# A change to a kernel

A Trainium2 kernel in raw Bass. Each change is traced through the code before it is run; then its result is given, and at the end why.

## The inputs

From the reference program:

~~~python
D_MODEL = 1024
BATCH = 1
SEQ = 256
DEPTH = 1
GRID_W = 64
HEAD_DIM = 64
N_Q_HEADS = 8
N_KV_HEADS = 2
Q_PER_KV = N_Q_HEADS // N_KV_HEADS
ATTN_WIDTH = N_Q_HEADS * HEAD_DIM
KV_WIDTH = N_KV_HEADS * HEAD_DIM
ROPE_THETA = 10000.0
Q_BLOCK = 128
HYENA_WIDTH = D_MODEL // 2
HYENA_ORDER = 2
SHORT_CONV = 3
FILTER_EMB = 33
FILTER_HIDDEN = 64
FAST_DECAY_PCT = 0.3
SLOW_DECAY_PCT = 1.5
DECAY_TARGET = 1e-2
N_BRANCHES = 2
IN_COLS = 3 * HYENA_WIDTH + ATTN_WIDTH + 2 * KV_WIDTH + N_BRANCHES * D_MODEL
N_EXPERTS = 32
TOP_K = 4
D_FF = D_MODEL
SWIGLU_LIMIT = 7.0
SWIGLU_ALPHA = 1.702
MOE_BLOCK = 256
EPS = 1e-6
kernel_name = "hybrid_hyena_gqa_axialrope_moe_encoder"
_drawn_inputs = setup_inputs
def setup_inputs(seed: int = 0) -> dict:
    key = jax.random.key(seed)
    ks = jax.random.split(key, 32)
    f32 = jnp.float32
    def nrm(k, shape, scale):
        return jax.random.normal(k, shape, f32) * scale
    Dp = DEPTH
    return {
        "x": jax.random.normal(ks[0], (BATCH, SEQ, D_MODEL), f32),
        "norm1_g": 1.0 + nrm(ks[1], (Dp, D_MODEL), 0.02),
        "w_in": nrm(ks[2], (Dp, D_MODEL, IN_COLS), D_MODEL ** -0.5),
        "conv_w": nrm(ks[3], (Dp, SHORT_CONV, 3 * HYENA_WIDTH), SHORT_CONV ** -0.5),
        "conv_b": nrm(ks[4], (Dp, 3 * HYENA_WIDTH), 0.02),
        "filt_w1": nrm(ks[5], (Dp, FILTER_EMB, FILTER_HIDDEN), FILTER_EMB ** -0.5),
        "filt_b1": nrm(ks[6], (Dp, FILTER_HIDDEN), 0.1),
        "filt_freq1": 1.0 + nrm(ks[7], (Dp, FILTER_HIDDEN), 0.05),
        "filt_w2": nrm(ks[8], (Dp, FILTER_HIDDEN, FILTER_HIDDEN), FILTER_HIDDEN ** -0.5),
        "filt_b2": nrm(ks[9], (Dp, FILTER_HIDDEN), 0.1),
        "filt_freq2": 1.0 + nrm(ks[10], (Dp, FILTER_HIDDEN), 0.05),
        "filt_w3": nrm(ks[11], (Dp, FILTER_HIDDEN, HYENA_ORDER * 2 * HYENA_WIDTH), FILTER_HIDDEN ** -0.5),
        "filt_b3": nrm(ks[12], (Dp, HYENA_ORDER * 2 * HYENA_WIDTH), 0.02),
        "hyena_d": nrm(ks[13], (Dp, HYENA_ORDER, HYENA_WIDTH), 0.5),
        "q_norm_g": 1.0 + nrm(ks[14], (Dp, HEAD_DIM), 0.02),
        "k_norm_g": 1.0 + nrm(ks[15], (Dp, HEAD_DIM), 0.02),
        "w_hyena_up": nrm(ks[16], (Dp, HYENA_WIDTH, D_MODEL), HYENA_WIDTH ** -0.5),
        "w_attn_up": nrm(ks[17], (Dp, ATTN_WIDTH, D_MODEL), ATTN_WIDTH ** -0.5),
        "w_out": nrm(ks[18], (Dp, D_MODEL, D_MODEL), D_MODEL ** -0.5),
        "norm2_g": 1.0 + nrm(ks[19], (Dp, D_MODEL), 0.02),
        "router_w": nrm(ks[20], (Dp, D_MODEL, N_EXPERTS), D_MODEL ** -0.5),
        "router_b": nrm(ks[21], (Dp, N_EXPERTS), 0.01),
        "expert_w1": nrm(ks[22], (Dp, N_EXPERTS, D_MODEL, 2 * D_FF), D_MODEL ** -0.5),
        "expert_b1": nrm(ks[23], (Dp, N_EXPERTS, 2 * D_FF), 0.02),
        "expert_w2": nrm(ks[24], (Dp, N_EXPERTS, D_FF, D_MODEL), D_FF ** -0.5),
        "expert_b2": nrm(ks[25], (Dp, N_EXPERTS, D_MODEL), 0.02),
    }
def setup_inputs(seed=0):
    import zlib
    import numpy as np
    out = dict(_drawn_inputs(seed))
    spreads = {}
    factors = {'conv_b': 3.158,
     'filt_freq1': 3.629,
     'filt_freq2': 12.937,
     'filt_b3': 13.785,
     'q_norm_g': 4.266,
     'k_norm_g': 4.262,
     'expert_b1': 5.161,
     'expert_b2': 5.931}
    for name, (base, spread) in spreads.items():
        noise = np.random.default_rng([zlib.crc32(name.encode()), seed]).standard_normal(out[name].shape)
        drawn = base * np.exp(spread * noise) if base else spread * noise
        out[name] = __import__('jax').numpy.asarray(drawn.astype(out[name].dtype))
    for name, factor in factors.items():
        out[name] = (out[name] * factor).astype(out[name].dtype)
    return out
~~~

## The kernel

This version passes the check below. Parts that the changes do not touch are left out, as marked.

~~~python
from contextlib import ExitStack
import numpy as np
import concourse.bass as bass
from concourse import mybir
from concourse.alu_op_type import AluOpType as ALU
# ... lines 6 to 11 stand in the diff
ds = bass.ds
P = 128
T = 256
TT = T // P
D = 1024
KD = D // P
HW = 512
NH, NKV, HD = 8, 2, 64
QPK = NH // NKV
NE, TOPK = 32, 4
FF = 1024
EPS = 1e-6
LIMIT, ALPHA = 7.0, 1.702
FEMB, FHID = 33, 64
NDFT = 2 * T - 1
SLOTS = 64
SLOT = 2048
NSLOT = 16
CHUNKS = 12
# ... lines 31 to 37 left out
C_ID, C_TRI, C_IOTA, C_WK = 0, 128, 256, 512
C_COS, C_SIN, C_IOL, C_E, C_BASE, C_ID4, C_ONE, C_IOE = 514, 578, 642, 674, 675, 676, 708, 836
C_FEAT = 868
C_COLS = C_FEAT + T
def tables():
# ... lines 43 to 60 left out
    c[:, C_ID4:C_ID4 + NE] = np.tile(np.eye(NE), (P // NE, 1))
# ... lines 62 to 73 left out
    feats = np.concatenate([t, np.cos(a), -np.sin(a)], -1).astype(f32)
# ... lines 75 to 97 left out
BANK = {g: n % 8 for n, g in enumerate(GROUPS)}
BANK |= {"wo00": 0, "wo01": 1, "wo10": 2, "th00": 4, "th01": 5, "wo11": 3, "th10": 6, "th11": 7,
# ... lines 100 to 108 stand in the diff
                 expert_b2, c_tab, c_dft, c_decay, out):
    with ExitStack() as ctx:
        def sb(name, shape, dt=F32):
            return ctx.enter_context(nc.sbuf_tensor(name, shape, dt))
# ... lines 113 to 120 stand in the diff
        b1p = sb("b1p", [P, 2 * FF], BF16)
# ... lines 122 to 131 left out
        over = sb("over", [P, 1], BF16)
# ... lines 133 to 135 left out
        rbias = sb("rbias", [P, 1])
# ... lines 137 to 141 left out
        def ringw(slot, off, n, parts=P):
            return ring[0:parts, slot * SLOT + off:slot * SLOT + off + n]
        def sh(off, n, parts=P):
            return shared[0:parts, off:off + n]
        tri16, ones16, eb16 = c16[:, 0:P], c16[:, P:2 * P], c16[:, 2 * P:2 * P + 2]
        ident = tab[:, C_ID:C_ID + P]
# ... lines 148 to 163 left out
        b1raw = ringw(3, 0, 2048, 96)
# ... lines 165 to 167 left out
        feats = ring[0:FEMB, m7:m7 + 256]
# ... lines 169 to 173 left out
        rows = ring[0:48, m7 + 1792:m7 + 1920]
        frow = ring[0:4, m7 + 1280:m7 + 1280 + FHID]
        fvec = ring[0:FHID, m7 + 1968:m7 + 1972]
# ... lines 177 to 183 left out
        fw1 = ring[0:FEMB, m8_ + 3584:m8_ + 3584 + 64]
        fw2 = ring[0:FHID, m8_ + 3648:m8_ + 3648 + 64]
        qkg = ring[:, m8_ + 3712:m8_ + 3840]
        farg = ring[0:FHID, m8_ + 3840:m8_ + 4096]
        kf = sh(0, 4096).rearrange("p (o r k n) -> p o r k n", o=2, r=2, k=2)
# ... lines 189 to 195 stand in the diff
        fsum = sh(8192, 2048).rearrange("p (t o n) -> p t o n", t=2, o=2)
        absf = sh(0, 4096).rearrange("p (t o d n) -> p t o d n", t=2, o=2, d=2)
# ... lines 198 to 221 left out
        lgT = dft[:, 768:1024]
# ... lines 223 to 233 stand in the diff
        x_std = sem("x_std")
# ... lines 235 to 252 left out
        b1_ready, b2_ready = sem("b1_parts_ready"), sem("b2_parts_ready")
# ... lines 254 to 267 left out
        pads_ready = sem("pads_ready")
# ... lines 269 to 279 left out
        def wait_filled(eng, g):
            eng.wait_ge(filled[BANK[g]], NTH[g])
        def wait_drained(eng, g):
# ... lines 283 to 291 stand in the diff
                return src.rearrange("o p n -> (o p) n")
            m = part - 8
            src = expert_w2[0, ds(e, 1), 2 * P * m:2 * P * (m + 1), :]
            return src.rearrange("o (k p) n -> p (o k) n", k=2)
        def slot_dst(slot, part):
            dst = ring[:, slot * SLOT:(slot + 1) * SLOT]
            return dst if part < 8 else dst.rearrange("p (k n) -> p k n", k=2)
        def take_parts(eng, t):
            eng.wait_ge(hi_ready, t + 1)
            eng.tensor_tensor(resid[t], hn[:, t, :], parts[:, 0, t, :], ALU.subtract).then_inc(res_ready[t], 1)
            if t == 0:
                third_part(eng, t)
        def third_part(eng, t):
# ... lines 305 to 310 stand in the diff
        def _(sp):
# ... lines 312 to 349 stand in the diff
                    for g in range(NKV):
                        sp.dma_start(dst[HD * g:HD * g + HD, :].rearrange("p (j n) -> p j n", j=QPK),
                                     w_attn_up[0, g * QPK * HD:(g + 1) * QPK * HD, :]
                                     .rearrange("(j c) n -> c j n", c=HD)).then_inc(done, 16)
                else:
                    h = int(name[2])
                    sp.dma_start(dst.rearrange("p (k n) -> p k n", k=4),
                                 w_out[0, 512 * h:512 * h + 512, :].rearrange("(k p) n -> p k n", p=P)).then_inc(done, 16)
            def first(c):
                sp.dma_start(slot_dst(c, c % CHUNKS), chunk_src(c // CHUNKS, c % CHUNKS)).then_inc(ld[c], 16)
            def wait_used(e, before, part):
                if part == 7:
                    sp.wait_ge(h_full, e + 1)
                elif part == 11:
# ... lines 364 to 400 stand in the diff
                    n = c + NSLOT
# ... lines 402 to 404 left out
            for n in range((TURNS - 1) * GROUP * CHUNKS + NSLOT, NCH):
                e, part = divmod(n - NSLOT, CHUNKS)
                wait_used(e, 10 * e, part)
# ... lines 408 to 423 left out
        def _(pe):
            def begin(g):
                if NTH[g] > 1:
                    pe.wait_ge(drained[BANK[g]], NTH[g] - 1)
# ... lines 428 to 440 stand in the diff
                    bk = begin(f"uT{i}")
# ... lines 442 to 446 left out
            pe.wait_ge(in_name["rows"], 32)
            bk = begin("vec")
            end(pe.transpose(bk[:, 0:48], rows, ident[0:48, 0:48]), "vec")
            pe.wait_ge(in_name["fvec"], 64)
            bk = begin("fv")
            end(pe.transpose(bk[0:FHID, 0:4], frow, ident[0:4, 0:4]), "fv")
            pe.wait_ge(in_name["feats"], 16)
# ... lines 454 to 481 stand in the diff
            pe.wait_ge(in_name["b3"], 16)
            for t in range(2):
                for c in range(4):
                    g = f"h{t}{c}"
# ... lines 486 to 505 stand in the diff
                end(pe.matmul(bk, ones, habs[:, o, :], start=True, stop=True), f"nrm{o}")
            pe.wait_ge(pm_ready, 8)
            pe.wait_ge(in_name["dft"], 16)
            for o in range(2):
                for k in range(2):
                    for r in range(2):
                        g = f"kf{o}{r}{k}"
                        bk = begin(g)
                        for t in range(2):
# ... lines 515 to 521 stand in the diff
                for t in range(2):
                    bk = begin(groups[t])
# ... lines 524 to 540 left out
            for t in range(2):
# ... lines 542 to 544 left out
                end(mm, f"tq{t}")
            bk = begin("tk")
# ... lines 547 to 553 stand in the diff
                for n, (r, k) in enumerate([(r, k) for k in range(2) for r in range(2)]):
# ... lines 555 to 559 left out
            for t in range(2):
                for j in range(4):
                    g = f"sc{t}{j}"
                    bk = begin(g)
                    for h in range(2):
# ... lines 565 to 572 stand in the diff
            def turn_probs(j, h):
# ... lines 574 to 592 left out
            for j in range(4):
                if j + 1 < 4:
# ... lines 595 to 602 stand in the diff
                for n, (r, k) in enumerate([(r, k) for k in range(2) for r in range(2)]):
# ... lines 604 to 610 stand in the diff
                        for k in range(4):
# ... lines 612 to 614 left out
                            mm = pe.matmul(bk[:, s * T:(s + 1) * T], w[:, k, m * P:(m + 1) * P], src[k],
                                           start=(k == 0), stop=(k == 3))
# ... lines 617 to 623 stand in the diff
                for k in range(KD):
# ... lines 625 to 817 left out
        def _(act):
            act.wait_ge(dve_step, 2)
            act.activation(mark[:, 4:5], mark[:, 5:6], ACT.Sqrt)
            for t in range(2):
                act.wait_ge(in_x[t], 16)
# ... lines 823 to 828 stand in the diff
            act.dma_start(dft[:], c_dft).then_inc(in_name["dft"], 16)
            for o in range(2):
# ... lines 831 to 841 stand in the diff
                wait_drained(act, "vec")
                wait_filled(act, f"z{i}")
                act.activation(zz[i], ps[:, BANK[f"z{i}"], 0:T], ACT.Identity,
                               bias=vecT[:, 36 + i:37 + i], scale=vecT[:, 12 + i:13 + i]).then_inc(z_scaled, 1)
# ... lines 846 to 868 stand in the diff
                drains(act.copy(dst, ps[:, BANK[g], :]), g)
            act.wait_ge(qz_zero, 1)
            for t in range(2):
# ... lines 872 to 875 left out
                drains(act.copy(qz[HD:P, QPK:NH, t * P:(t + 1) * P], src[HD:P]), g)
            wait_filled(act, "tk")
# ... lines 878 to 883 stand in the diff
                    act.wait_ge(mx_ready, 4 * t + j + 1)
                    for h in range(2):
# ... lines 886 to 896 stand in the diff
                    wait_filled(act, g)
                    drains(act.copy(ptb[2 * (j % 2) + h].rearrange("p s t -> p (s t)"), ps[:, BANK[g], :]), g)
            take_probs(0)
            take_probs(1)
            for j in range(4):
                wait_filled(act, f"pv{j}")
# ... lines 903 to 909 stand in the diff
# ... lines 910 to 915 left out
                if t == 0:
                    act.copy(parts[:, 0, t, :], hn[:, t, :]).then_inc(hi_ready, 1)
# ... lines 918 to 959 left out
        def _(v):
# ... lines 961 to 984 left out
            v.tensor_scalar(stat[:, 2:4], stat[:, 0:2], 1.0 / D, EPS, ALU.mult, ALU.add).then_inc(x_var, 1)
            v.wait_ge(x_std, 1)
            link(v.reciprocal(stat[:, 6:8], stat[:, 4:6]))
            v.wait_ge(in_name["g1b"], 16)
# ... lines 989 to 1003 stand in the diff
                link(v.scalar_tensor_tensor(zz[i][:, 1:T], zp[:, 0:T - 1], vecT[:, i:i + 1], zz[i][:, 1:T], ALU.mult, ALU.add))
                drains(v.scalar_tensor_tensor(zz[i][:, 0:T - 1], zp[:, 1:T], vecT[:, 24 + i:25 + i], zz[i][:, 0:T - 1],
                                              ALU.mult, ALU.add), f"z{i}")
# ... lines 1007 to 1014 stand in the diff
                    g = f"h{t}{c}"
                    wait_filled(v, g)
                    drains(v.tensor_tensor(hk[:, t, c // 2, c % 2, :], ps[:, BANK[g], :], decay[:, t, :], ALU.mult), g)
# ... lines 1018 to 1023 stand in the diff
            v.tensor_tensor(habs, habs, absf[:, 1, :, 1, :], ALU.add).then_inc(habs_ready, 1)
            v.wait_ge(in_name["qkg"], 32)
# ... lines 1026 to 1028 left out
            for t in range(2):
                for a in range(2):
                    g = qkg[:, 64 * a:64 * a + 64].rearrange("p (i two) -> p two i", two=2)
                    scale = HD ** -0.5 if a == 0 else 1.0
                    for n, (eo, trig) in enumerate(((0, cs), (1, sn), (0, sn), (1, cs))):
                        ins = v.scalar_tensor_tensor(rope[:, t, 4 * a + n, :], g[:, eo, :], scale, trig[t], ALU.mult, ALU.mult)
            link(ins)
            v.wait_ge(qk_sq, 4)
            for t in range(2):
                link(v.tensor_reduce(stat[:, 8 + 10 * t:18 + 10 * t], sq[t].rearrange("p (h c) -> p h c", c=HD), AX.X, ALU.add))
            v.tensor_scalar(stat[:, 8:28], stat[:, 8:28], 1.0 / HD, EPS, ALU.mult, ALU.add).then_inc(qk_var, 1)
            v.wait_ge(qk_std, 1)
            link(v.reciprocal(stat[:, 8:28], stat[:, 28:48]))
            for t in range(2):
                rs = stat[:, 8 + 10 * t:18 + 10 * t].unsqueeze(2)
                drains(v.tensor_tensor(qn[t][:, 0:NH, :], ps[:, BANK[f"q{t}"], :].rearrange("p (h c) -> p h c", c=HD),
# ... lines 1045 to 1048 left out
            def rotate(src, heads, tables, dst):
                x0, x1 = src[:, :, 0::2], src[:, :, 1::2]
# ... lines 1051 to 1056 left out
                out_ = dst.rearrange("p (j g c) -> p g j c", g=NKV, j=per)
                link(v.tensor_tensor(out_[:, :, :, 0::2], view[0], view[1], ALU.subtract))
                v.tensor_tensor(out_[:, :, :, 1::2], view[2], view[3], ALU.add).then_inc(qk_ready, 1)
                done[0] += 1
                v.wait_ge(qk_ready, done[0])
            done = [0]
            for o in range(2):
                wait_filled(v, f"nrm{o}")
                drains(v.reciprocal(rinv[:, o, :], ps[:, BANK[f"nrm{o}"], :]), f"nrm{o}")
            v.wait_ge(in_name["dbc"], 32)
# ... lines 1067 to 1079 left out
            for t in range(2):
# ... lines 1081 to 1086 stand in the diff
                    yr, ys = (ps[:, BANK[f"{prefix}{r}{k}"], :] for r in range(2))
# ... lines 1088 to 1091 left out
                    drains(v.tensor_tensor(prod[:, 2, :], yr, ks, ALU.mult), f"{prefix}0{k}")
                    wait_filled(v, f"{prefix}1{k}")
                    link(v.tensor_tensor(prod[:, 1, :], ys, ks, ALU.mult))
                    drains(v.tensor_tensor(prod[:, 3, :], ys, kr_, ALU.mult), f"{prefix}1{k}")
                    v.tensor_tensor(spec[:, 0, k, :], prod[:, 0, :], prod[:, 1, :], ALU.subtract).then_inc(spec_ready, 1)
# ... lines 1097 to 1099 left out
            wait_drained(v, "kf111")
# ... lines 1101 to 1106 stand in the diff
                drains(v.tensor_tensor(vT[:, t, :], ps[:, BANK[f"ia{t}"], :], x1T[:, t, :], ALU.mult), f"ia{t}")
# ... lines 1108 to 1115 left out
            for n in range(8):
# ... lines 1117 to 1119 left out
                                ALU.max, negate=True).then_inc(mx_ready, 1)
# ... lines 1121 to 1127 stand in the diff
                drains(v.tensor_tensor(x2z[i], ps[:, BANK[g], 0:T], x2z[i], ALU.mult), g)
            for i in range(4):
                g = f"uh{i}"
                wait_filled(v, g)
                wait_drained(v, f"gh{i}")
                drains(v.tensor_tensor(mT[:, 2 * i:2 * i + 2, :], ps[:, BANK[g], :].rearrange("p (m t) -> p m t", m=2),
# ... lines 1134 to 1142 left out
            for t in range(2):
                for w in range(2):
                    g = f"wo{t}{w}"
                    part = xh[:, t, w * 512:(w + 1) * 512]
# ... lines 1147 to 1267 left out
            for t in range(2):
                for w in range(2):
# ... lines 1270 to 1273 left out
                    part = xh[:, t, w * 512:(w + 1) * 512]
                    v.tensor_tensor(part, ps[:, 2 * t + w, :], part, ALU.add).then_inc(out_ready, 1)
        @block.gpsimd
        def _(pool):
# ... lines 1278 to 1280 left out
            count = [0]
# ... lines 1282 to 1284 left out
            def split(out_, raw, done):
                step(pool.memset(out_[96:P, :], 0.0))
                step(pool.tensor_copy(out_[0:96, :], raw))
                step(pool.tensor_tensor(raw, raw, out_[0:96, :], ALU.subtract))
                step(pool.tensor_copy(out_[32:64, :], raw[32:64, :]))
# ... lines 1290 to 1295 stand in the diff
                    f, b = hk[:, t, o, 0, :], hk[:, t, o, 1, :]
                    pool.tensor_tensor(fsum[:, t, o, :], f, b, ALU.add).then_inc(pm_ready, 1)
# ... lines 1298 to 1305 stand in the diff
_INS = ["x", "norm1_g", "w_in", "conv_w", "conv_b", "filt_w1", "filt_b1", "filt_freq1", "filt_w2",
# ... lines 1307 to 1326 left out
~~~

## The check

Each version is built for the chip and then run in the instruction-level simulator with its race detector on. The run must end, and the outputs must be finite and agree with the reference within bounds. A version can fail by a data race, a semaphore race, a deadlock, NaN or inf, wrong values, a read of memory that it has not written, or a refusal by the build. The simulator fills memory that was never written with NaN and refuses most reads of bytes that still belong to an earlier tile.

## Change 1, to the kernel above

~~~diff
--- before.py
+++ after.py
@@ -6,6 +6,7 @@
 ACT = mybir.ActivationFunctionType
 AX = mybir.AxisListType
 F32 = mybir.dt.float32
+F32R = mybir.dt.float32r
 BF16 = mybir.dt.bfloat16
 I32 = mybir.dt.int32
 U32 = mybir.dt.uint32
@@ -100,9 +101,12 @@
          "lg": 4, "lt": 5, "rk": 6, "lp": 5, "ls": 4}
 ORDER = list(BANK)
 NTH = {g: sum(BANK[x] == BANK[g] for x in ORDER[:n + 1]) for n, g in enumerate(ORDER)}
-LOADS = ["v", "q", "kv", "x1", "x2", "gh0", "gh1", "ga0", "ga1", "hu", "au", "wo0", "wo1"]
-LAST_USE = ["z3", "q1", "kv1", "z7", "z11", "gh1", "gh3", "ga1", "ga3", "uh3", "ua3", "wo11", "wo11"]
-PAIR_SLOT = [14, 10, 12]
+UNITS = [("v0", "z1"), ("v1", "z3"), ("q0", "q0"), ("q1", "q1"), ("kv", "kv1"), ("x10", "z5"), ("x11", "z7"),
+         ("x20", "z9"), ("x21", "z11")] + [(f"gh{i}", f"gh{i}") for i in range(4)] + [(f"ga{i}", f"ga{i}") for i in range(4)]
+UNIT = {name: n for n, (name, _) in enumerate(UNITS)}
+UNIT_RAW, UNIT_HI, U_LO = (10, 11, 12), (13, 14), 15
+U_HI = 10240
+WIDE = {"hu": 8, "au": 4, "wo0": 10, "wo1": 12}
 def hybrid_block(nc, x, norm1_g, w_in, conv_w, conv_b, filt_w1, filt_b1, filt_freq1, filt_w2,
                  filt_b2, filt_freq2, filt_w3, filt_b3, hyena_d, q_norm_g, k_norm_g, w_hyena_up,
                  w_attn_up, w_out, norm2_g, router_w, router_b, expert_w1, expert_b1, expert_w2,
@@ -113,8 +117,12 @@
         def sem(name):
             return ctx.enter_context(nc.semaphore(name))
         ps = ctx.enter_context(nc.psum_tensor("ps", [P, 8, 512], F32))
+        ring_at = -(-nc.sbuf_base // 32) * 32
         ring = sb("ring", [P, NSLOT * SLOT])
+        shared_at = -(-nc.sbuf_base // 32) * 32
         shared = sb("shared", [P, 14336])
+        ringr = nc.alloc_sbuf_tensor_at("ring_parts", [P, 6 * SLOT], F32R, offset=ring_at + 10 * SLOT * 4)
+        uparts = nc.alloc_sbuf_tensor_at("u_parts", [P, 2048], F32R, offset=shared_at + U_HI * 4)
         xh = sb("xh", [P, TT, D])
         tab = sb("tab", [P, C_FEAT])
         dft = sb("dft", [P, 4 * T])
@@ -189,7 +197,8 @@
         ghy = sh(4096, 2048).rearrange("p (m t) -> p m t", m=8)
         gat = sh(6144, 2048).rearrange("p (m t) -> p m t", m=8)
         mT = sh(8192, 2048).rearrange("p (m t) -> p m t", m=8)
-        uT = sh(10240, 2048).rearrange("p (k t) -> p k t", k=8)
+        uhi = uparts[:].rearrange("p (k t) -> p k t", k=8)
+        ulo = ringr[:, (U_LO - 10) * SLOT:(U_LO - 9) * SLOT].rearrange("p (k t) -> p k t", k=8)
         x2z = zz[8:12]
         yat = sh(13312, 1024).rearrange("p (j t) -> p j t", j=4)
         sq = [sh(4096 + 640 * t, 640) for t in range(2)]
@@ -223,11 +232,15 @@
         filled = [sem(f"bank_filled{b}") for b in range(8)]
         drained = [sem(f"bank_drained{b}") for b in range(8)]
         in_x = [sem(f"in_x{t}") for t in range(TT)]
+        in_ident = sem("in_ident")
         in_tab = sem("in_tab")
-        in_v0 = sem("in_v_first_columns")
         in_name = {n: sem("in_" + n) for n in
                    ("g1b", "feats", "rows", "fw1", "fw2", "fw3", "b3", "fvec", "decay", "dft", "dbc", "qkg", "b1", "rw", "rb", "g2b", "b2")}
-        in_pair = [sem(f"in_pair{i}") for i in range(3)]
+        in_unit = [sem(f"in_unit{i}") for i in range(3)]
+        in_wide = {n: sem(f"in_{n}") for n in WIDE}
+        unit_hi, unit_lo = sem("unit_rounded"), [sem(f"unit_rest{i}") for i in range(2)]
+        uhi_ready = sem("u_rounded")
+        q_left = sem("unit_q0_used")
         dve_step = sem("dve_step")
         pool_step = sem("pool_step")
         x_ss = sem("x_sumsq")
@@ -283,9 +296,15 @@
             eng.wait_ge(drained[BANK[g]], NTH[g])
         def drains(ins, g):
             ins.then_inc(drained[BANK[g]], 1)
-        def pair_of(n):
-            s = PAIR_SLOT[n % 3]
-            return ring[:, s * SLOT:(s + 2) * SLOT], 16 * (n // 3 + 1)
+        def unit_raw(n):
+            return ringw(UNIT_RAW[n % 3], 0, 2048)
+        def unit_parts(n):
+            return [ringr[:, (s - 10) * SLOT:(s - 9) * SLOT] for s in (UNIT_HI[n % 2], UNIT_RAW[n % 3])]
+        def wait_unit_used(eng, n):
+            if UNITS[n][0] == "q0":
+                eng.wait_ge(q_left, 1)
+            else:
+                wait_filled(eng, UNITS[n][1])
         def chunk_src(e, part):
             if part < 8:
                 src = expert_w1[0, ds(e, 1), P * part:P * part + P, :]
@@ -305,6 +324,10 @@
             eng.wait_ge(mid16_ready, t + 1)
             eng.tensor_tensor(parts[:, 2, t, :], resid[t], parts[:, 1, t, :], ALU.subtract).then_inc(lo_ready[t], 1)
             eng.wait_ge(lo_ready[t], 1)
+        def rest_of_unit(eng, n):
+            eng.wait_ge(unit_hi, n + 1)
+            rounded, rest = unit_parts(n)
+            eng.tensor_tensor(rest, unit_raw(n), rounded.bitcast(F32), ALU.subtract).then_inc(unit_lo[n % 2], 1)
         NCH = NE * CHUNKS
         block = ctx.enter_context(nc.Block())
         @block.sync
@@ -312,38 +335,21 @@
             for t in range(TT):
                 sp.dma_start(xh[:, t, :], x[0, P * t:P * t + P, :]).then_inc(in_x[t], 16)
             sp.dma_start(g1b, norm1_g.partition_broadcast(P)).then_inc(in_name["g1b"], 16)
-            sp.dma_start(tab[:], c_tab[:, 0:C_FEAT]).then_inc(in_tab, 16)
-            sp.dma_start(rows[0:36, :], conv_w[0].rearrange("a (c p) -> (a c) p", p=P)).then_inc(in_name["rows"], 16)
-            sp.dma_start(rows[36:48, :], conv_b[0].rearrange("(c p) -> c p", p=P)).then_inc(in_name["rows"], 16)
-            for i, v in enumerate((filt_b1, filt_freq1, filt_b2, filt_freq2)):
-                sp.dma_start(frow[i:i + 1, :], v).then_inc(in_name["fvec"], 16)
-            sp.dma_start(feats, c_tab[0:FEMB, C_FEAT:C_COLS]).then_inc(in_name["feats"], 16)
-            sp.dma_start(fw1, filt_w1[0]).then_inc(in_name["fw1"], 16)
-            sp.dma_start(fw2, filt_w2[0]).then_inc(in_name["fw2"], 16)
-            cols = {"v": 0, "x1": HW, "x2": 2 * HW, "q": 3 * HW}
+            sp.dma_start(ident, c_tab[:, C_ID:C_ID + P]).then_inc(in_ident, 16)
             c_kv = 3 * HW + NH * HD
             c_g = c_kv + 2 * NKV * HD
-            for i in range(2):
-                cols[f"gh{i}"] = c_g + 512 * i
-                cols[f"ga{i}"] = c_g + D + 512 * i
-            def load_pair(n):
-                name = LOADS[n]
-                dst, _ = pair_of(n)
+            cols = {"v": 0, "x1": HW, "x2": 2 * HW, "q": 3 * HW, "gh": c_g, "ga": c_g + D}
+            def load_unit(n):
+                name = UNITS[n][0]
                 if n >= 3:
-                    wait_filled(sp, LAST_USE[n - 3])
-                done = in_pair[n % 3]
-                if name == "kv":
-                    sp.dma_start(dst[:, 0:2048].rearrange("p (k n) -> p k n", k=8),
-                                 w_in[0, :, c_kv:c_kv + 256].rearrange("(k p) n -> p k n", p=P)).then_inc(done, 16)
-                elif name == "v":
-                    for a, b, sem_ in ((0, P, in_v0), (P, 512, done)):
-                        sp.dma_start(dst.rearrange("p (k n) -> p k n", k=8)[:, :, a:b],
-                                     w_in[0, :, a:b].rearrange("(k p) n -> p k n", p=P)).then_inc(sem_, 16)
-                elif name in cols:
-                    c = cols[name]
-                    sp.dma_start(dst.rearrange("p (k n) -> p k n", k=8),
-                                 w_in[0, :, c:c + 512].rearrange("(k p) n -> p k n", p=P)).then_inc(done, 16)
-                elif name == "hu":
+                    wait_unit_used(sp, n - 3)
+                c = c_kv if name == "kv" else cols[name[:-1]] + 256 * int(name[-1])
+                sp.dma_start(unit_raw(n).rearrange("p (k n) -> p k n", k=8),
+                             w_in[0, :, c:c + 256].rearrange("(k p) n -> p k n", p=P)).then_inc(in_unit[n % 3], 16)
+            def load_wide(name):
+                s = WIDE[name]
+                dst, done = ring[:, s * SLOT:(s + 2) * SLOT], in_wide[name]
+                if name == "hu":
                     sp.dma_start(dst.rearrange("p (k n) -> p k n", k=4),
                                  w_hyena_up[0].rearrange("(k p) n -> p k n", p=P)).then_inc(done, 16)
                 elif name == "au":
@@ -364,37 +370,51 @@
                     sp.wait_ge(y_full, e + 1)
                 else:
                     sp.wait_ge(chunk_used, before + (part + 1 if part < 7 else part))
-            for n in range(8):
-                load_pair(n)
+            load_unit(0)
+            sp.dma_start(rows[0:36, :], conv_w[0].rearrange("a (c p) -> (a c) p", p=P)).then_inc(in_name["rows"], 16)
+            sp.dma_start(rows[36:48, :], conv_b[0].rearrange("(c p) -> c p", p=P)).then_inc(in_name["rows"], 16)
+            for i, v in enumerate((filt_b1, filt_freq1, filt_b2, filt_freq2)):
+                sp.dma_start(frow[i:i + 1, :], v).then_inc(in_name["fvec"], 16)
+            sp.dma_start(feats, c_tab[0:FEMB, C_FEAT:C_COLS]).then_inc(in_name["feats"], 16)
+            sp.dma_start(fw1, filt_w1[0]).then_inc(in_name["fw1"], 16)
+            sp.dma_start(tab[:, P:], c_tab[:, P:C_FEAT]).then_inc(in_tab, 16)
+            sp.dma_start(fw2, filt_w2[0]).then_inc(in_name["fw2"], 16)
+            for n in range(1, 12):
+                load_unit(n)
             wait_drained(sp, "z11")
             wait_drained(sp, "ia1")
             wait_filled(sp, "sc13")
             for c in (0, 1, 2):
                 first(c)
-            load_pair(8)
+            for n in range(12, 16):
+                load_unit(n)
             wait_filled(sp, "fb11")
             first(3)
-            load_pair(9)
             wait_filled(sp, "pv3")
-            for c in (4, 5, 7, 8, 9):
-                first(c)
-            load_pair(10)
+            load_wide("hu")
+            load_unit(16)
+            load_wide("au")
+            first(7)
+            wait_filled(sp, "ga3")
+            load_wide("wo0")
+            load_wide("wo1")
+            sp.dma_start(rbias[0:NE, :], router_b[0].unsqueeze(1)).then_inc(in_name["rb"], 16)
             wait_filled(sp, "ib3")
-            first(6)
             sp.dma_start(rw, router_w[0].rearrange("(k p) e -> p k e", p=P)).then_inc(in_name["rw"], 16)
-            sp.wait_ge(pads_ready, 1)
-            sp.dma_start(rbias[0:NE, :], router_b[0].unsqueeze(1)).then_inc(in_name["rb"], 16)
             sp.wait_ge(spec_ready, 8)
             for i in range(3):
                 sp.dma_start(b2raw[32 * i:32 * i + 32, :], expert_b2[0]).then_inc(in_name["b2"], 16)
             sp.dma_start(g2b, norm2_g.partition_broadcast(P)).then_inc(in_name["g2b"], 16)
-            load_pair(11)
-            load_pair(12)
-            for c in (10, 11):
-                wait_filled(sp, LAST_USE[10])
+            for c in (6, 14, 15):
                 first(c)
-            for c in (12, 13, 14, 15):
-                wait_filled(sp, "wo11")
+            wait_filled(sp, "uh3")
+            for c in (8, 9):
+                first(c)
+            wait_filled(sp, "ua3")
+            for c in (4, 5):
+                first(c)
+            wait_filled(sp, "wo11")
+            for c in (10, 11, 12, 13):
                 first(c)
             with sp.Fori(0, TURNS - 1) as it:
                 for c in range(GROUP * CHUNKS):
@@ -428,13 +448,14 @@
                 return ps[:, BANK[g], :]
             def end(mm, g):
                 mm.then_inc(filled[BANK[g]], 1)
-            def pair(name, k):
-                n = LOADS.index(name)
-                words, count = pair_of(n)
-                extra = 16 if (n % 3 == 1 and n >= 10) else 0
-                pe.wait_ge(in_pair[n % 3], count + extra)
-                return words.rearrange("p (k n) -> p k n", k=k)
-            pe.wait_ge(in_tab, 16)
+            def wide(name):
+                pe.wait_ge(in_wide[name], 32 if name == "au" else 16)
+                return ring[:, WIDE[name] * SLOT:(WIDE[name] + 2) * SLOT].rearrange("p (k n) -> p k n", k=4)
+            def unit(name):
+                n = UNIT[name]
+                pe.wait_ge(unit_lo[n % 2], n // 2 + 1)
+                return [a.rearrange("p (k n) -> p k n", k=8) for a in unit_parts(n)]
+            pe.wait_ge(in_ident, 16)
             for t in range(2):
                 pe.wait_ge(u_ready, t + 1)
                 for i in range(4):
@@ -454,28 +475,44 @@
             pe.wait_ge(in_name["fw1"], 16)
             bk = begin("f1")
             end(pe.matmul(bk[0:FHID, 0:T], fw1, feats, start=True, stop=True), "f1")
-            def project_cols(load, tiles, groups, per_bank, first=0):
-                if groups[0] == "z0":
-                    pe.wait_ge(in_v0, 16)
-                    w = pair_of(0)[0].rearrange("p (k n) -> p k n", k=8)
-                else:
-                    w = pair(load, 8)
-                for i in range(first, tiles, per_bank):
-                    g = groups[i // per_bank]
-                    bk = begin(g)
-                    for s in range(per_bank):
-                        for k in range(KD):
-                            if groups[0] == "z0" and k % 2 == 0:
-                                wait_drained(pe, f"uT{k // 2}")
-                            mm = pe.matmul(bk[:, s * T:(s + 1) * T], w[:, k, (i + s) * P:(i + s + 1) * P],
-                                           uT[:, k, :], start=(k == 0), stop=(k == KD - 1))
-                    end(mm, g)
-            project_cols("v", 1, ["z0"], 1)
+            def project_tile(w, i, out_):
+                whi, wlo = (a[:, :, i * P:(i + 1) * P] for a in w)
+                for k in range(KD):
+                    if out_ is z0_bank and k % 2 == 0:
+                        wait_drained(pe, f"uT{k // 2}")
+                    pe.matmul(out_, wlo[:, k, :], uhi[:, k, :], start=(k == 0), stop=False)
+                    pe.matmul(out_, whi[:, k, :], ulo[:, k, :], start=False, stop=False)
+                    mm = pe.matmul(out_, whi[:, k, :], uhi[:, k, :], start=False, stop=(k == KD - 1))
+                return mm
+            def project_z(name, first):
+                w = unit(name)
+                for i in range(2):
+                    g = f"z{first + i}"
+                    end(project_tile(w, i, begin(g)[:, 0:T]), g)
+            def project_gate(g):
+                w = unit(g)
+                bk = begin(g)
+                for i in range(2):
+                    mm = project_tile(w, i, bk[:, i * T:(i + 1) * T])
+                end(mm, g)
+            def project_rows(w, t, out_):
+                whi, wlo = w
+                tok = slice(t * P, (t + 1) * P)
+                for k in range(KD):
+                    pe.matmul(out_, uhi[:, k, tok], wlo[:, k, :], start=(k == 0), stop=False)
+                    pe.matmul(out_, ulo[:, k, tok], whi[:, k, :], start=False, stop=False)
+                    mm = pe.matmul(out_, uhi[:, k, tok], whi[:, k, :], start=False, stop=(k == KD - 1))
+                return mm
+            w = unit("v0")
+            z0_bank = begin("z0")[:, 0:T]
+            end(project_tile(w, 0, z0_bank), "z0")
+            z0_bank = None
             pe.wait_ge(in_name["fw2"], 16)
             pe.wait_ge(f_out, 1)
             bk = begin("f2")
             end(pe.matmul(bk[0:FHID, 0:T], fw2, h1, start=True, stop=True), "f2")
-            project_cols("v", 4, [None, "z1", "z2", "z3"], 1, 1)
+            end(project_tile(w, 1, begin("z1")[:, 0:T]), "z1")
+            project_z("v1", 2)
             pe.wait_ge(f_out, 2)
             pe.wait_ge(pads_ready, 1)
             pe.wait_ge(in_name["fw3"], 16)
@@ -486,20 +523,16 @@
                     bk = begin(g)
                     end(pe.matmul(bk, h2e[:, t * P:(t + 1) * P], fw3[:, c * HW:(c + 1) * HW],
                                   start=True, stop=True), g)
-            w = pair("q", 8)
-            for t in range(2):
-                bk = begin(f"q{t}")
-                for k in range(KD):
-                    mm = pe.matmul(bk, uT[:, k, t * P:(t + 1) * P], w[:, k, :], start=(k == 0), stop=(k == KD - 1))
-                end(mm, f"q{t}")
-            n = LOADS.index("kv")
-            pe.wait_ge(in_pair[n % 3], pair_of(n)[1])
-            w = pair_of(n)[0][:, 0:2048].rearrange("p (k n) -> p k n", k=8)
-            for t in range(2):
-                bk = begin(f"kv{t}")
-                for k in range(KD):
-                    mm = pe.matmul(bk[:, 0:256], uT[:, k, t * P:(t + 1) * P], w[:, k, :], start=(k == 0), stop=(k == KD - 1))
-                end(mm, f"kv{t}")
+            w = unit("q0")
+            for t in range(2):
+                mm = project_rows(w, t, begin(f"q{t}")[:, 0:256])
+            mm.then_inc(q_left, 1)
+            w = unit("q1")
+            for t in range(2):
+                end(project_rows(w, t, ps[:, BANK[f"q{t}"], 256:512]), f"q{t}")
+            w = unit("kv")
+            for t in range(2):
+                end(project_rows(w, t, begin(f"kv{t}")[:, 0:256]), f"kv{t}")
             pe.wait_ge(habs_ready, 1)
             for o in range(2):
                 bk = begin(f"nrm{o}")
@@ -515,7 +548,8 @@
                             src = fsum[:, t, o, :] if r == 0 else hk[:, t, o, 1, :]
                             mm = pe.matmul(bk, basis[r][t][:, k * P:(k + 1) * P], src, start=(t == 0), stop=(t == 1))
                         end(mm, g)
-            project_cols("x1", 4, [f"z{i}" for i in range(4, 8)], 1)
+            project_z("x10", 4)
+            project_z("x11", 6)
             def turn_z(groups, first):
                 for i in range(4):
                     wait_drained(pe, f"z{first + i}")
@@ -547,7 +581,8 @@
             for t in range(2):
                 mm = pe.transpose(bk[:, t * P:(t + 1) * P], kr[t], ident)
             end(mm, "tk")
-            project_cols("x2", 4, [f"z{i}" for i in range(8, 12)], 1)
+            project_z("x20", 8)
+            project_z("x21", 10)
             pe.wait_ge(spec_ready, 4)
             for t in range(2):
                 bk = begin(f"ia{t}")
@@ -565,8 +600,8 @@
                         mm = pe.matmul(bk[:, h * T:(h + 1) * T], qz[:, h * QPK + j, t * P:(t + 1) * P], kT,
                                        start=True, stop=True)
                     end(mm, g)
-            for i in range(2):
-                project_cols(f"gh{i}", 4, [f"gh{2 * i}", f"gh{2 * i + 1}"], 2)
+            for i in range(4):
+                project_gate(f"gh{i}")
             wait_drained(pe, "ia0")
             wait_drained(pe, "ia1")
             forward("fb", vT)
@@ -595,8 +630,8 @@
                     for h in range(2):
                         turn_probs(j + 1, h)
                 attend(j)
-            for i in range(2):
-                project_cols(f"ga{i}", 4, [f"ga{2 * i}", f"ga{2 * i + 1}"], 2)
+            for i in range(4):
+                project_gate(f"ga{i}")
             pe.wait_ge(spec_ready, 8)
             for i in range(4):
                 bk = begin(f"ib{i}")
@@ -604,7 +639,7 @@
                     mm = pe.matmul(bk[:, 0:T], spec[:, r, k, i * P:(i + 1) * P], basis[r][k], start=(n == 0), stop=(n == 3))
                 end(mm, f"ib{i}")
             def up(load, groups, src, made):
-                w = pair(load, 4)
+                w = wide(load)
                 for i in range(4):
                     bk = begin(groups[i])
                     for s in range(2):
@@ -617,7 +652,7 @@
                     end(mm, groups[i])
             up("hu", [f"uh{i}" for i in range(4)], x2z, "ib")
             up("au", [f"ua{i}" for i in range(4)], [yat[:, j, :] for j in range(4)], "pv")
-            wa, wb = pair("wo0", 4), pair("wo1", 4)
+            wa, wb = wide("wo0"), wide("wo1")
             def project_out(t, h):
                 g = f"wo{t}{h}"
                 bk = begin(g)
@@ -823,6 +858,17 @@
                 act.activation(u[:, t, :], xh[:, t, :], ACT.Square, accum_out=stat[:, t:t + 1]).then_inc(x_ss, 1)
             act.wait_ge(x_var, 1)
             act.activation(stat[:, 4:6], stat[:, 2:4], ACT.Sqrt).then_inc(x_std, 1)
+            def round_unit(n):
+                act.wait_ge(in_unit[n % 3], 16 * (n // 3 + 1))
+                if n >= 2:
+                    wait_unit_used(act, n - 2)
+                act.copy(unit_parts(n)[0], unit_raw(n)).then_inc(unit_hi, 1)
+            round_unit(0)
+            for i in range(4):
+                wait_filled(act, f"uT{i}")
+                act.copy(uhi[:, 2 * i:2 * i + 2, :].rearrange("p k t -> p (k t)"), ps[:, BANK[f"uT{i}"], :]).then_inc(uhi_ready, 1)
+            for g in range(3):
+                act.dma_start(b1raw[32 * g:32 * g + 32, :], expert_b1[0]).then_inc(in_name["b1"], 16)
             act.dma_start(fw3[0:FHID, :], filt_w3[0]).then_inc(in_name["fw3"], 16)
             act.dma_start(fw3[FHID:FHID + 1, :], filt_b3).then_inc(in_name["b3"], 16)
             act.dma_start(decay.rearrange("p t n -> p (t n)"), c_decay).then_inc(in_name["decay"], 16)
@@ -831,11 +877,7 @@
                 act.dma_start(dbc[:, o, :], hyena_d[0, o:o + 1, :].partition_broadcast(P)).then_inc(in_name["dbc"], 16)
             act.dma_start(qkg[:, 0:64], q_norm_g.partition_broadcast(P)).then_inc(in_name["qkg"], 16)
             act.dma_start(qkg[:, 64:128], k_norm_g.partition_broadcast(P)).then_inc(in_name["qkg"], 16)
-            for g in range(3):
-                act.dma_start(b1raw[32 * g:32 * g + 32, :], expert_b1[0]).then_inc(in_name["b1"], 16)
-            for i in (0, 2):
-                wait_filled(act, f"uT{i}")
-                drains(act.copy(uT[:, 2 * i:2 * i + 2, :].rearrange("p k t -> p (k t)"), ps[:, BANK[f"uT{i}"], :]), f"uT{i}")
+            round_unit(1)
             act.wait_ge(f_arg, 1)
             act.activation(h1, farg, ACT.Sin).then_inc(f_out, 1)
             def scale_z(i):
@@ -846,23 +888,31 @@
             scale_z(0)
             act.wait_ge(f_arg, 2)
             act.activation(h2e[0:FHID, :], farg, ACT.Sin).then_inc(f_out, 1)
-            for i in range(1, 4):
+            scale_z(1)
+            round_unit(2)
+            for i in range(2, 4):
                 scale_z(i)
+            round_unit(3)
             act.wait_ge(hk_ready, 2)
             for t in range(2):
                 for c in range(4):
                     wait_drained(act, f"h{t}{c}")
                 act.activation(absf[:, t], hk[:, t], ACT.Abs).then_inc(abs_ready, 1)
+            round_unit(4)
             for t in range(2):
                 wait_filled(act, f"q{t}")
                 act.activation(sq[t][:, 0:512], ps[:, BANK[f"q{t}"], :], ACT.Square).then_inc(qk_sq, 1)
+            round_unit(5)
             for t in range(2):
                 wait_filled(act, f"kv{t}")
                 act.activation(sq[t][:, 512:640], ps[:, BANK[f"kv{t}"], 0:128], ACT.Square).then_inc(qk_sq, 1)
             act.wait_ge(qk_var, 1)
             act.activation(stat[:, 28:48], stat[:, 8:28], ACT.Sqrt).then_inc(qk_std, 1)
+            round_unit(6)
             for i in range(4, 8):
                 scale_z(i)
+                if i % 2:
+                    round_unit(7 + (i - 5) // 2)
             act.wait_ge(b1_ready, 1)
             for g, dst in (("tv0", vT[:, 0, :]), ("tv1", vT[:, 1, :]), ("tx0", x1T[:, 0, :]), ("tx1", x1T[:, 1, :])):
                 wait_filled(act, g)
@@ -878,6 +928,8 @@
             drains(act.copy(kT, ps[:, BANK["tk"], 0:T]), "tk")
             for i in range(8, 12):
                 scale_z(i)
+                if i % 2:
+                    round_unit(9 + (i - 9) // 2)
             for t in range(2):
                 for j in range(4):
                     g, i = f"sc{t}{j}", 2 * (4 * t + j)
@@ -886,11 +938,13 @@
                         ins = act.activation(probs[:, t, h * QPK + j, :], ps[:, BANK[g], h * T:(h + 1) * T], ACT.Exp,
                                              bias=smax[:, i + h:i + h + 1], accum_out=smax[:, 16 + i + h:17 + i + h])
                     drains(ins, g)
-            def open_gate(groups, dst):
+            def open_gate(groups, dst, first, last):
                 for i, g in enumerate(groups):
                     wait_filled(act, g)
                     drains(act.activation(dst[:, 2 * i:2 * i + 2, :].rearrange("p m t -> p (m t)"), ps[:, BANK[g], :], ACT.Sigmoid), g)
-            open_gate([f"gh{i}" for i in range(4)], ghy)
+                    if first + i <= last:
+                        round_unit(first + i)
+            open_gate([f"gh{i}" for i in range(4)], ghy, UNIT["gh2"], UNIT["ga1"])
             def take_probs(j):
                 for h in range(2):
                     g = f"pt{j}{h}"
@@ -903,7 +957,7 @@
                 drains(act.copy(yat[:, j, :], ps[:, BANK[f"pv{j}"], 0:T]), f"pv{j}")
                 if j + 2 < 4:
                     take_probs(j + 2)
-            open_gate([f"ga{i}" for i in range(4)], gat)
+            open_gate([f"ga{i}" for i in range(4)], gat, UNIT["ga2"], UNIT["ga3"])
             for t in range(2):
                 for w in range(2):
                     wait_drained(act, f"wo{t}{w}")
@@ -989,15 +1043,19 @@
             for t in range(2):
                 v.scalar_tensor_tensor(u[:, t, :], xh[:, t, :], stat[:, 6 + t:7 + t], g1b, ALU.mult, ALU.mult).then_inc(u_ready, 1)
             v.wait_ge(u_ready, 2)
-            for i in (1, 3):
-                wait_filled(v, f"uT{i}")
-                drains(v.tensor_copy(uT[:, 2 * i:2 * i + 2, :].rearrange("p k t -> p (k t)"), ps[:, BANK[f"uT{i}"], :]), f"uT{i}")
+            rest_of_unit(v, 0)
+            for i in range(4):
+                v.wait_ge(uhi_ready, i + 1)
+                part = (slice(None), slice(2 * i, 2 * i + 2), slice(None))
+                drains(v.tensor_tensor(ulo[part].rearrange("p k t -> p (k t)"), ps[:, BANK[f"uT{i}"], :],
+                                       uhi[part].rearrange("p k t -> p (k t)").bitcast(F32), ALU.subtract), f"uT{i}")
             wait_filled(v, "vec")
             drains(v.tensor_copy(vecT, ps[:, BANK["vec"], 0:48]), "vec")
             wait_filled(v, "fv")
             drains(v.tensor_copy(fvec, ps[0:FHID, BANK["fv"], 0:4]), "fv")
             wait_drained(v, "fv")
             filter_arg("f1", 0, 1)
+            rest_of_unit(v, 1)
             def outer_taps(i):
                 v.wait_ge(z_scaled, i + 1)
                 zp = ps[:, BANK[f"z{i}"], 0:T]
@@ -1007,8 +1065,11 @@
             wait_drained(v, "vec")
             outer_taps(0)
             filter_arg("f2", 2, 2)
-            for i in range(1, 4):
+            outer_taps(1)
+            rest_of_unit(v, 2)
+            for i in range(2, 4):
                 outer_taps(i)
+            rest_of_unit(v, 3)
             v.wait_ge(in_name["decay"], 16)
             for t in range(2):
                 for c in range(4):
@@ -1018,6 +1079,7 @@
                     if t == 0 and c % 2:
                         wait_drained(v, g)
                         v.memset(hk[0:1, 0, c // 2, 1, :], 0.0).then_inc(hk_ready, 1)
+            rest_of_unit(v, 4)
             v.wait_ge(abs_ready, 2)
             link(v.tensor_tensor(habs, absf[:, 0, :, 0, :], absf[:, 0, :, 1, :], ALU.add))
             link(v.tensor_tensor(habs, habs, absf[:, 1, :, 0, :], ALU.add))
@@ -1081,6 +1143,8 @@
                 rotate(qn[t][:, 0:NH, :], NH, rope[:, t, 0:4, :], qr[t])
                 for i in range(4 + 2 * t, 6 + 2 * t):
                     outer_taps(i)
+                if t == 1:
+                    rest_of_unit(v, 8)
                 rotate(qn[t][:, NH:NH + NKV, :], NKV, rope[:, t, 4:8, :], kr[t])
             def filter_product(prefix, o):
                 for k in range(2):
@@ -1101,6 +1165,8 @@
             filter_product("fa", 0)
             for i in range(8, 12):
                 outer_taps(i)
+                if i % 2:
+                    rest_of_unit(v, 9 + (i - 9) // 2)
             for t in range(2):
                 wait_drained(v, f"tx{t}")
                 wait_filled(v, f"ia{t}")
@@ -1121,7 +1187,11 @@
                 if n >= 1:
                     normalise(n - 1)
             normalise(7)
+            rest_of_unit(v, 12)
+            rest_of_unit(v, 14)
             filter_product("fb", 1)
+            rest_of_unit(v, 15)
+            rest_of_unit(v, 16)
             for i in range(4):
                 g = f"ib{i}"
                 wait_filled(v, g)
@@ -1290,6 +1360,8 @@
                 step(pool.tensor_copy(out_[64:96, :], raw[64:96, :]))
                 pool.tensor_tensor(out_[64:96, :], raw[64:96, :], out_[64:96, :], ALU.subtract).then_inc(done, 1)
                 pool.wait_ge(done, 1)
+            pool.wait_ge(in_name["b1"], 48)
+            split(b1p, b1raw, b1_ready)
             for t in range(2):
                 pool.wait_ge(abs_ready, t + 1)
                 for o in range(2):
@@ -1298,8 +1370,8 @@
                     pool.wait_ge(pm_ready, 4 * t + 2 * o + 1)
                     pool.tensor_tensor(b, f, b, ALU.subtract).then_inc(pm_ready, 1)
                     pool.wait_ge(pm_ready, 4 * t + 2 * o + 2)
-            pool.wait_ge(in_name["b1"], 48)
-            split(b1p, b1raw, b1_ready)
+            for n in (5, 6, 7, 11, 13):
+                rest_of_unit(pool, n)
             pool.wait_ge(in_name["b2"], 48)
             split(b2p, b2raw, b2_ready)
             third_part(pool, 1)
~~~

### Trace

1. Diff in order.
 - Head: `F32R`; `UNITS` (17 units), `UNIT_RAW` slots 10 to 12, `UNIT_HI` slots 13 and 14, `U_LO` slot 15, `WIDE` start slots 8, 4, 10, 12.
 - Allocation: `ringr` over ring slots 10 to 15; `uparts` over `shared` words 10240 to 12287; `uhi` and `ulo` replace `uT`.
 - Semaphores: `in_ident`, `in_unit`, `in_wide`, `unit_hi`, `unit_lo`, `uhi_ready`, `q_left` come; `in_v0`, `in_pair` go.
 - SP: unit loads, later `tab`, wide loads, new order of first chunks.
 - PE: three products per projection; `q` in two column halves.
 - ACT: `round_unit`, all four uT copies, later DMA issue.
 - DVE and Pool: `rest_of_unit`; Pool runs `split(b1p...)` earlier.

2. Indices. Names 0 to 16: v0, v1, q0, q1, kv, x10, x11, x20, x21, gh0 to gh3 (9 to 12), ga0 to ga3 (13 to 16). `cols[name[:-1]] + 256 * int(name[-1])` gives x11 = 512+256, gh3 = c_g+768, q1 = 1536+256; kv uses `c_kv`. Each gate group formerly took two 128-column tiles, the same 256 columns. The columns agree.

3. Is every unit rounded once, in order? ACT calls 0, 1, 2, 3, 4, 5, 6, then i=5 and 7 give 7, 8; i=9 and 11 give 9, 10; the `gh` gates give 11 to 14; the `ga` gates give 15 and 16 (17 is past `last`). So `unit_hi` reaches n+1 exactly at unit n. Rests: DVE 0 to 4, 8, 9, 10, 12, 14, 15, 16; Pool 5, 6, 7, 11, 13. All 17 appear once.

4. Can `unit_lo[n % 2]` be met by the wrong increment? Unit 5 (Pool) is the third on parity 1, unit 3 (DVE) the second. `rest_of_unit(5)` needs `unit_hi` 6; `round_unit(5)` first does `wait_unit_used(act, 3)`, which is q1 filled, and PE reached that after its wait for count 2. Parity 0, units 4 (DVE) and 6 (Pool): round 6 waits for kv1 filled. The same chain holds at 11 and 13, so one count has one possible source.

5. Slot reuse. Unit 0 uses raw 10 and high 13; unit 2 uses raw 12 and high 13, and waits for z1. Unit 3 loads slot 10 after z1. The rest is written over the raw words, so a reload must follow PE's reads, not only ACT's; `wait_unit_used(sp, n - 3)` waits for PE's last group. For q0 there is no filled bank, and `mm.then_inc(q_left, 1)` sits on the last matmul of t=1. The Trainium skill's TensorE page says matmuls complete in program order, so this covers t=0. Middle trip: unit 8 uses raw 12 after unit 5's z5, high 13 after unit 6's z7. Last: unit 16 uses raw 11 after ga0, high 13 after ga1. `in_unit` 16*(n//3+1) gives 96 for unit 16, the sixth load on index 1. Loads of one index never fly together.

6. Deadlock, early part. PE z0 needs rest 0: DVE after `u_ready`, ACT round 0 after one load. ACT copies uT0 to uT3, DVE subtracts after `uhi_ready`, PE waits `drained`. ACT round 1 only needs its load, so h1 follows `f_arg` 1. PE runs z0, f2, z1; ACT scales z0, does h2e, scales z1, rounds 2; DVE outer 0, f2, outer 1, rest 2. PE z2 and z3 need rest 1, already made. Round 3 needs z3. Round 4 needs `q_left`, whose matmuls need rest 2 and drained h banks; DVE drains every h before it blocks in `rest_of_unit(v, 4)`. Round 5 follows q1 and precedes the kv squares; kv needs rest 4, not round 5. No cycle.

7. Deadlock, middle. Pool: b1 split, then `abs_ready`, `pm_ready`, rests 5, 6, 7. The b1 DMAs are issued by ACT after the uT copies, before any abs, so the earlier split cannot block itself. ACT round 7 needs z5, round 8 needs z7. DVE's rest 8 stands after outer taps 7, which ACT's scale of z7 precedes; round 8 comes right after. x21 then has its rest. Rests 9 and 10 follow outer taps 9 and 11.

8. Deadlock, late. gh0 filled, round 11, Pool rest 11. gh1, round 12 (load 12 after gh0; SP stands past sc13 by then), DVE rest 12 after `normalise(7)`. gh2 needs 11, gh3 needs 12. DVE blocks at rest 14 before `fb`; round 14 needs gh3 and load 14 (after gh2). PE issues gh3 before `forward("fb", vT)`, so DVE is not awaited through fb. Load 15 needs gh3, before SP's fb11 wait. Round 16 needs load 16, issued after pv3, hu and ga0. ga3 needs rest 16, which DVE runs before ib0; PE runs ib after ga3. The chain ends.

9. Final slot handover. hu takes 8 and 9, au 4 and 5 after pv3; the passing code wrote chunks 4, 5, 8, 9 there at that same wait. Chunks 14 and 15 come after ga3 and ib3, hence past all reads of high slot 14 and of `ulo`. 8 and 9 follow uh3, 4 and 5 ua3, 10 to 13 wo11. All of 0 to 15 are loaded once, with one `ld[c]` each. au has two DMAs and `wide` waits for 32.

10. PSUM flags. `project_gate` opens the second half with start after the first half closed; q1 starts columns 256:512 after q0's half closed. By the Trainium skill's PSUM page, `first_mm` clears bits, not data, so finished columns survive. q1 skips `begin`, but the bank was begun at q0 and has no other group between. ACT and DVE on a uT bank: `v.wait_ge(uhi_ready, i + 1)` separates them, which also closes a collision.

11. Operands. Both matmul operands are F32R, each written by an instruction with F32R output (ACT copies, DVE and Pool subtracts). The DVE subtract on uT has one PSUM and one SBUF input; Pool's rests touch SBUF only. Dropping low times low loses a tiny term. `out_ is z0_bank` is true only for z0, since the name is None later. How the builder treats `alloc_sbuf_tensor_at` is outside the printed lines; the two offsets match word 10240 and slot 10.

12. Removed waits. PE's `in_tab` wait became `in_ident`; PE's shown early transposes read only `ident`. Could cosine, ones or other table columns now be read unordered? The definitions and possible `in_tab` waits of DVE lie in left-out lines (961 to 984, 1026 to 1028), so this stays open and is not counted as a fault. The `pads_ready` wait before `rbias` went; PE waits for `pads_ready` before the h groups, and SP waits for ga3, later on PE, so it stays ordered.

13. Forecast: no printed line leads to a failure. The riskiest new access is the in-place rest over the raw words with a reload behind it, closed by `wait_unit_used(sp, n - 3)`. The remaining doubt is a table read that relied on PE's old `in_tab` wait, and then the F32R aliases. A pass is expected.

Verdict before the run: it passes the check (chance of passing: 71 in 100).

### Result

The version passed the check.

## Why change 1 passed

A near version failed with a data race:

~~~text
RaceCondition: Single-core race (core 0)
WRITE(ring) without proper synchronization with prior op WRITE(ring) that updates in_unit0 to 16, but this WRITE only waited on in_unit0 >= 0. Both are SDMA packets (numbered per (queue, engine) ring, over the whole run, in the order their producers registered them): prior is packets on HWDGE queue of SP (qSPDynamicHW) engines 0,1,2,3,4,5,6,7,8,9,10,11,12,13,14,15 (#13 on engine 0); current is packets on HWDGE queue of SP (qSPDynamicHW) engines 0,1,2,3,4,5,6,7,8,9,10,11,12,13,14,15 (#16 on engine 0): same ring (engine 0), but no packet from #13 up to (not including) #16 carries DMB or WB, and  [cut]
[cut]
~~~

From that version to this one (the hunks that bear on the fault; 21 others are left out):

~~~diff
--- before.py
+++ after.py
@@ -345,5 +343,5 @@
                 name = UNITS[n][0]
                 if n >= 3:
-                    pass
+                    wait_unit_used(sp, n - 3)
                 c = c_kv if name == "kv" else cols[name[:-1]] + 256 * int(name[-1])
                 sp.dma_start(unit_raw(n).rearrange("p (k n) -> p k n", k=8),
~~~

The easiest break is the reuse of the three raw slots. `unit_raw(n)` takes `UNIT_RAW[n % 3]`, so units 0 and 3 both land in slot 10 and both raise `in_unit[0]`.

This version runs `wait_unit_used(sp, n - 3)` before each reload. For unit 3 that waits for z1. PE reaches z1 only after `unit_lo`, hence after ACT's `act.wait_ge(in_unit[n % 3], 16 * (n // 3 + 1))`. The first load has therefore landed, and the rest written over it has been read.

The near version had `pass` there. Its SP order before the unit loads is not printed; the kernel before the change issued 13 SP DMAs ahead of its weight loads (2 x, g1b, tab, 2 rows, 4 frow, feats, fw1, fw2). If the near version kept that order, then counting from zero with one number per DMA, unit 0 is #13 and unit 3 is #16. The message reports a WRITE of `ring` that "only waited on in_unit0 >= 0" against the WRITE that brings `in_unit0` to 16. Likely that pair is units 3 and 0.

The message supplies the checker's rule. The Trainium skill's DMA page agrees: two DMAs on one queue are not ordered, and the issuer has to wait on completion. One wait here covers both the write order and the reads of the old data.

The trace in hindsight. Step 5 decided it: it quoted `wait_unit_used(sp, n - 3)`, required PE's last use as well as ACT's, and noted that loads of one index are never in flight together, which is what the near version broke.

Recounted and right: 17 units; unit 8 on raw 12 and high 13; unit 16 on raw 11 after ga0, with 96 as the sixth load; 16 first chunks. 

Step 12 left open table reads that had relied on PE's old `in_tab` wait. Step 11 left the `alloc_sbuf_tensor_at` aliases to the builder. The pass settles both for the build and the simulator; neither was run on a chip. Step 12 raised a doubt, not a second fault.

To carry over. When loads rotate through a few buffers with one semaphore each and an engine's instructions read them, check that each reload waits for the last reader of the old contents, and that this wait also implies the earlier load's completion; issue order on one DMA queue gives neither.
